# A change to a kernel

A Trainium2 kernel in Tile. Each change is traced through the code before it is run; then its result is given, and at the end why.

## The inputs

From the reference program:

~~~python
D_MODEL = 1024
BATCH = 1
SEQ = 1024
DEPTH = 1
CTX_LEN = 256
GRID_W = 64
LRU_WIDTH = 512
LRU_HEADS = 8
LRU_HEAD_DIM = LRU_WIDTH // LRU_HEADS
LRU_CONV_W = 4
LRU_CONV_LEFT = 2
LRU_C = 8.0
MLA_HEADS = 8
QK_NOPE_DIM = 64
QK_ROPE_DIM = 32
QK_HEAD_DIM = QK_NOPE_DIM + QK_ROPE_DIM
V_HEAD_DIM = 64
Q_LORA_RANK = 256
KV_LORA_RANK = 128
MLA_WIDTH = MLA_HEADS * V_HEAD_DIM
MLA_SCALE = QK_HEAD_DIM ** -0.5
ROPE_PAIRS_PER_AXIS = QK_ROPE_DIM // 4
ROPE_BASE = 10000.0
Q_BLOCK = 128
MIX_WIDTH = LRU_WIDTH + MLA_WIDTH
OFF_GATE = LRU_WIDTH
OFF_CQ = 2 * LRU_WIDTH
OFF_CKV = OFF_CQ + Q_LORA_RANK
OFF_KR = OFF_CKV + KV_LORA_RANK
IN_PROJ_WIDTH = OFF_KR + QK_ROPE_DIM
D_FF = 2816
FFN_CONV_W = 3
FFN_CONV_LEFT = 1
N_MOD = 6
NORM_EPS = 1e-6
kernel_name = "hybrid_rglru_mla_convffn_dit_layer"
~~~

The reference program's inputs, by name, type and shape:

~~~text
x: float32 [1, 1024, 1024]
c: float32 [1, 1024]
ctx: float32 [1, 256, 1024]
c_ctx: float32 [1024]
w_mod: float32 [1, 1024, 6144]
b_mod: float32 [1, 6144]
g_pre_mix: float32 [1, 1024]
g_post_mix: float32 [1, 1024]
g_pre_ffn: float32 [1, 1024]
g_post_ffn: float32 [1, 1024]
w_in: float32 [1, 1024, 1440]
lru_conv_w: float32 [1, 4, 512]
lru_conv_b: float32 [1, 512]
lru_w_a: float32 [1, 2, 8, 64, 64]
lru_b_a: float32 [1, 2, 512]
lru_w_x: float32 [1, 2, 8, 64, 64]
lru_b_x: float32 [1, 2, 512]
lru_lambda: float32 [1, 2, 512]
mla_g_q: float32 [1, 256]
mla_w_uq: float32 [1, 256, 768]
mla_g_kv: float32 [1, 128]
mla_w_ukv: float32 [1, 128, 1024]
w_out: float32 [1, 1024, 1024]
ffn_w_up: float32 [1, 1024, 5632]
ffn_conv_w: float32 [1, 3, 5632]
ffn_conv_b: float32 [1, 5632]
ffn_w_down: float32 [1, 2816, 1024]
~~~

## The kernel

This version passes the check below. Parts that the changes do not touch are left out, as marked.

~~~python
from contextlib import ExitStack
import concourse.bass as bass
import concourse.tile as tile
from concourse import mybir
from concourse._compat import with_exitstack
F32 = mybir.dt.float32
F32R = mybir.dt.float32r
AF = mybir.ActivationFunctionType
ALU = mybir.AluOpType
AX = mybir.AxisListType
PSUM = bass.MemoryType.PSUM
D = 1024
SEQ = 1024
CTX = 256
NTOK = SEQ + CTX
KC = 8
HEADS = 8
FF = 2816
EPS = 1e-6
TOKW = 416
_OFF = {}
_n = 0
# ... lines 23 to 26 left out
NPK = _n
@with_exitstack
def hybrid_layer_kernel(ctx: ExitStack, tc: tile.TileContext, A, out):
    nc = tc.nc
    V, S, G, T = nc.vector, nc.scalar, nc.gpsimd, nc.tensor
    cst = ctx.enter_context(tc.tile_pool(name="cst", bufs=1))
    sp_ = ctx.enter_context(tc.tile_pool(name="sp", bufs=4))
    lp = ctx.enter_context(tc.tile_pool(name="lp", bufs=30))
    wp = ctx.enter_context(tc.tile_pool(name="wp", bufs=5))
    rp_ctx = ExitStack()
    rp = rp_ctx.enter_context(tc.tile_pool(name="rp", bufs=12, reuse_waits="tile"))
    cnt = [0]
    def L(dt=F32, shape=(128, 1024)):
        cnt[0] += 1
        return lp.tile(list(shape), dt, tag="L", name=f"l{cnt[0]}")
    def W(dt=F32, shape=(128, 1024)):
        cnt[0] += 1
        return wp.tile(list(shape), dt, tag="W", name=f"w{cnt[0]}")
    def R(dt=F32, shape=(128, 1280)):
        cnt[0] += 1
        return rp.tile(list(shape), dt, tag="R", name=f"r{cnt[0]}")
    def C(shape, dt=F32):
        cnt[0] += 1
        return cst.tile(list(shape), dt, name=f"c{cnt[0]}")
    def f(ap):
        return ap.bitcast(F32)
    def copy(e, o, i):
        if e == "a":
            S.activation(o, i, AF.Copy)
        elif e == "v":
            V.tensor_copy(o, i)
        else:
            G.tensor_scalar(out=o, in0=i, scalar1=1.0, scalar2=1.0, op0=ALU.mult, op1=ALU.mult)
    def lo(e, o, src, hi):
        return (V if e == "v" else G).tensor_tensor(o, src, f(hi), ALU.subtract)
    def split(src, hi, lo_, eh, el):
        copy(eh, hi, src)
        return lo(el, lo_, src, hi)
    pk = C([128, NPK])
    nc.sync.dma_start(out=pk, in_=A["pk"])
    ident = C([128, 128])
    nc.sync.dma_start(out=ident, in_=A["ident"])
    ropet = C([128, 2, 8, 32])
    def P(name, i=0, n=None):
        o, w = _OFF[name]
        n = w - i if n is None else n
        return pk[:, o + i:o + i + n]
    def rstd_of(dst, ss, n, inv, eps=EPS):
        cnt[0] += 1
        vt = sp_.tile([128, 2, 10], F32, tag="rs", name=f"rs{cnt[0]}")
        v, t = vt[:, 0, 0:n], vt[:, 1, 0:n]
        V.tensor_scalar(out=v, in0=ss, scalar1=inv, scalar2=eps, op0=ALU.mult, op1=ALU.add)
        S.activation(t, v, AF.Sqrt)
        V.reciprocal(out=dst, in_=t)
        V.tensor_tensor(t, dst, dst, ALU.mult)
        V.scalar_tensor_tensor(out=t, in0=t, scalar=-0.5, in1=v, op0=ALU.mult, op1=ALU.mult)
        V.scalar_tensor_tensor(out=dst, in0=t, scalar=1.5, in1=dst, op0=ALU.add, op1=ALU.mult)
# ... lines 84 to 94 left out
    for h in range(2):
        V.tensor_tensor(sel2[:, h:h + 1], ident[:, 64 * h:64 * h + 1], ident[:, 64 * h + 32:64 * h + 33], ALU.add)
    tc_ms = ExitStack()
    tc_ms.enter_context(tc.manual_schedule())
    xt = {}
    ss = C([128, 10])
    rs = C([128, 10])
    def load_x(i, page=None):
        t = xt[i] = (page or W)()[:, :D]
        src = A["ctx"][i * 128:(i + 1) * 128, :] if i < 2 else A["x"][(i - 2) * 128:(i - 1) * 128, :]
        return nc.sync.dma_start(out=t, in_=src)
    pe_ctx = ExitStack()
    ps0 = pe_ctx.enter_context(tc.tile_pool(name="ps0", bufs=1, space=PSUM, reuse_waits="tile"))
    def bank0():
        cnt[0] += 1
        return ps0.tile([128, 512], F32, tag="q", name=f"q{cnt[0]}", bufs=4)
    def mod_raw(b, kp):
        raw = L(F32, (128, 2, 512))
        r = (b * 4 + kp) * 128
        nc.sync.dma_start(out=raw, in_=A["w_m1"][r:r + 128, :].rearrange("p (k n) -> p k n", k=2))
        return raw
    hhi, hlo = {}, {}
    def h_rng(hh, k, t0, n):
        if t0 >= SEQ:
            return hh["c", k // 4][:, k % 4, t0 - SEQ:t0 - SEQ + n]
        return hh[t0 // 512, k // 2][:, k % 2, t0 % 512:t0 % 512 + n]
    px_of = {}
    def h_squares(g):
        for i in (2 * g, 2 * g + 1):
            S.activation(L(), xt[i], AF.Square, accum_out=ss[:, i:i + 1])
    def h_norm(g, n=1):
        sl = slice(2 * g, 2 * (g + n))
        rstd_of(rs[:, sl], ss[:, sl], 2 * n, 1.0 / D)
        for i in range(2 * g, 2 * (g + n)):
            V.tensor_scalar(out=xt[i], in0=xt[i], scalar1=rs[:, i:i + 1], scalar2=None, op0=ALU.mult)
    def h_tr(g):
        px_of[g] = [bank0().rearrange("p (k n) -> p k n", k=2) for _ in range(4)]
        for i in (2 * g, 2 * g + 1):
            for k in range(8):
                T.transpose(px_of[g][k // 2][:, k % 2, (i % 2) * 128:(i % 2) * 128 + 128], xt[i][:, k * 128:(k + 1) * 128], ident)
    def h_tr01(b, gs=(0, 1)):
        if (0, b) not in px_of:
            px_of[0, b] = [bank0() for _ in range(2)]
        for j in range(2):
            k = 2 * b + j
            for g in gs:
                for i in (2 * g, 2 * g + 1):
                    T.transpose(px_of[0, b][j][:, i * 128:(i + 1) * 128], xt[i][:, k * 128:(k + 1) * 128], ident)
    def h_affine(e, o, src, k, s):
        if e == "a":
            S.activation(o, src, AF.Identity, scale=a1[:, k, s:s + 1], bias=s1[:, k, s:s + 1])
        else:
            V.tensor_scalar(out=o, in0=src, scalar1=a1[:, k, s:s + 1], scalar2=s1[:, k, s:s + 1], op0=ALU.mult, op1=ALU.add)
    tmp01 = {}
    def h_mod01(b, gs=(0, 1)):
        if b not in tmp01:
            tmp01[b] = L(F32, (128, 2, 512))
        for j in range(2):
            for g in gs:
                c = slice(g * 256, g * 256 + 256)
                h_affine('av'[g], tmp01[b][:, j, c], px_of[0, b][j][:, c], 2 * b + j, 1 - g)
    def h_split01(b, gs=(0, 1)):
        if b % 2 == 0 and 0 in gs:
            hhi["c", b // 2], hlo["c", b // 2] = L(F32R, (128, 4, 256)), L(F32R, (128, 4, 256))
        if 1 in gs:
            hhi[0, b], hlo[0, b] = L(F32R, (128, 2, 512)), L(F32R, (128, 2, 512))
        c = slice(2 * (b % 2), 2 * (b % 2) + 2)
        for g in gs:
            h_, l_ = (x["c", b // 2][:, c, :] if g == 0 else x[0, b][:, :, 0:256] for x in (hhi, hlo))
            split(tmp01[b][:, :, g * 256:g * 256 + 256], h_, l_, "g", "v")
    def h_mod(g):
# ... lines 166 to 173 left out
        for kp in range(4):
            if o == 0:
                hhi[half, kp], hlo[half, kp] = L(F32R, (128, 2, 512)), L(F32R, (128, 2, 512))
            src = tmps[kp // 2][:, 2 * (kp % 2):2 * (kp % 2) + 2, :]
            last = split(src, hhi[half, kp][:, :, o:o + 256], hlo[half, kp][:, :, o:o + 256], "g", "v")
        return last
    wtr, wt_hi, wt_lo = [], [], []
    def load_tok(i):
        t = R(F32, (128, 2, TOKW))
        nc.sync.dma_start(out=t, in_=A["w_tok"][:, i * 2 * TOKW:(i + 1) * 2 * TOKW].rearrange("p (k n) -> p k n", k=2))
        wtr.append(t)
    def split_tok(i):
        h_, l_ = R(F32R, (128, 2, TOKW)), R(F32R, (128, 2, TOKW))
        split(wtr[i], h_, l_, "g", "g")
        wt_hi.append(h_)
        wt_lo.append(l_)
# ... lines 190 to 192 left out
    def mod_copy(b):
        mrow[b] = L(F32, (128, 512))
        S.activation(mrow[b], mm.pop(b), AF.Copy)
    def mod_tr(b):
        mpt[b] = bank0()[:, 0:8].rearrange("p (k n) -> p k n", k=4)
        for m in range(4):
            T.matmul(mpt[b][:, m, :], mrow[b][:, m * 128:(m + 1) * 128], sel, start=True, stop=True)
    def mod_sum(b):
        t = C([128, 2, 2])
        c = slice(2 * b, 2 * b + 2)
        bsc, bsh, gpm = (p[:, :, None].to_broadcast([128, 2, 2]) for p in (P("bmod", 2 * b, 2), P("bmod", 8 + 2 * b, 2), P("gpm", 2 * b, 2)))
        V.tensor_tensor(t, mpt[b][:, 0:2], bsc, ALU.add)
        V.scalar_tensor_tensor(out=a1[:, c], in0=t, scalar=1.0, in1=gpm, op0=ALU.add, op1=ALU.mult)
        V.tensor_tensor(s1[:, c], mpt.pop(b)[:, 2:4], bsh, ALU.add)
# ... lines 207 to 213 left out
    def tok_mm(i, ks):
        t0 = SEQ + i * 128 if i < 2 else (i - 2) * 128
        if i not in po_of:
            po_of[i] = ps0.tile([128, TOKW], F32, tag="po", name=f"po{i}", bufs=4)
        po = po_of[i]
        for k in ks:
            a_hi, a_lo = h_rng(hhi, k, t0, 128), h_rng(hlo, k, t0, 128)
            b_hi, b_lo = wt_hi[k // 2][:, k % 2, :], wt_lo[k // 2][:, k % 2, :]
            T.matmul(po, a_hi, b_hi, start=(k == 0), stop=False)
            T.matmul(po, a_hi, b_lo, start=False, stop=False)
            T.matmul(po, a_lo, b_hi, start=False, stop=(k == 7))
    def tok_out(i):
        if i % 2 == 0:
            tokraw[i // 2] = L(F32, (128, 2, TOKW))
        raw = tokraw[i // 2][:, i % 2, :]
        S.activation(raw, po_of[i], AF.Copy)
        S.activation(junk[:, 0:256], raw[:, 0:256], AF.Square, accum_out=ssq[:, i:i + 1])
        S.activation(junk[:, 256:384], raw[:, 256:384], AF.Square, accum_out=ssk[:, i:i + 1])
    order = [(b, kp) for b in range(4) for kp in range(4)]
    pend = {}
    def fetch(n):
        if n < 16:
            pend[order[n]] = mod_raw(*order[n])
            if n % 4 == 1:
                load_tok(n // 4)
    def mod_mm(n):
        b, kp = order[n]
        if kp == 0:
            mm[b] = bank0()
        raw = pend.pop(order[n])
        for j in range(2):
            k = kp * 2 + j
            g = 32 * (k % 4)
            T.matmul(mm[b][g:g + 32, :], cs[:, k, :], raw[:, j, :], start=k < 4, stop=k >= 4, tile_position=(0, g))
    def tok01(i, b):
        tok_mm(i, (2 * b, 2 * b + 1))
# ... lines 250 to 309 left out
    for i in range(6, 9):
        load_x(i)
    nc.sync.dma_start(out=ropet, in_=A["rope"].rearrange("p (c t d) -> p c t d", c=2, t=8))
    split_tok(3)
    mod_sum(3)
# ... lines 315 to 328 left out
    gt_d = ctx.enter_context(tc.tile_pool(name="gtd", bufs=1, space=bass.MemoryType.DRAM)).tile([2, D], F32, name="gt")
    w2 = {}
    acc2 = {}
    def mod2_load(s):
        n, kp = divmod(s, 4)
        col = (2, 1, 0, 3)[n]
        w2[s] = R(), R()
        for j in range(2):
            k = 2 * kp + j
            nc.sync.dma_start(out=w2[s][j][:, :D], in_=A["w_mod"][k * 128:(k + 1) * 128, col * 1024:(col + 1) * 1024])
    def mod2_step(s):
        n, kp = divmod(s, 4)
# ... lines 341 to 345 left out
        for j in range(2):
            for h in range(2):
                g = 64 * h + 32 * j
                T.matmul(acc2[n][g:g + 32, :], cs[:, 2 * kp + j, :], ws_[j][:, h * 512:(h + 1) * 512], start=kp == 0, stop=kp == 3,
                         tile_position=(0, g))
        if kp == 3:
            mr = R()
            S.activation(mr[:, 0:512], acc2.pop(n), AF.Copy)
            po = ps_small()
            if n < 2:
                pt = po[:, 0:8].rearrange("p (m h) -> p m h", h=2)
                for m in range(4):
                    T.matmul(pt[:, m, :], mr[:, m * 128:(m + 1) * 128], sel2, start=True, stop=True)
                V.tensor_copy(mod2[:, n].rearrange("p (h m) -> p m h", h=2), pt)
            else:
                T.matmul(po[0:2, :], sel2, mr[:, 0:512], start=True, stop=True)
                r = 2 * (n - 2)
                rw, gr = (mr[0:2, 512 + 256 * x:768 + 256 * x] for x in range(2))
                for h in range(2):
                    c = slice(h * 256, (h + 1) * 256)
                    for x, q_ in ((rw, r), (gr, r + 1)):
                        nc.sync.dma_start(out=x, in_=A["rows"][q_:q_ + 1, :].rearrange("o (a b) -> (o a) b", a=2)[:, c])
                    V.tensor_tensor(rw, po[0:2, c], rw, ALU.add)
                    V.tensor_tensor(rw, rw, gr, ALU.mult)
                    nc.sync.dma_start(out=gt_d[n - 2:n - 1, :].rearrange("o (a b) -> (o a) b", a=2)[:, c], in_=rw)
    def gt_row(n, page):
        nc.sync.dma_start(out=page, in_=gt_d[n:n + 1, :].to_broadcast([128, D]))
        return page
    for g in range(2, 5):
# ... lines 375 to 386 left out
        tok_out(2 * g + 1)
    tc_ms.close()
    pe_ctx.close()
    pe_ctx = ExitStack()
    ps1 = pe_ctx.enter_context(tc.tile_pool(name="ps1", bufs=2, space=PSUM, reuse_waits="tile"))
    CH3 = ((0, 512), (512, 512), (1024, 256))
    def load_w(src):
        t = W()
        nc.sync.dma_start(out=t, in_=src)
        return t
    def prep_w(raw, eh, el):
        hi, lw = W(F32R), W(F32R)
        split(raw, hi, lw, eh, el)
        return hi, lw
    def proj(w, chunks, name):
        hi, lw = w
        po = ps1.tile([128, 1536], F32, tag="big", name=name, bufs=2)
        for k in range(8):
            wh, wl = hi[:, k * 128:(k + 1) * 128], lw[:, k * 128:(k + 1) * 128]
            for t0, n in chunks:
                T.matmul(po[:, t0:t0 + n], wh, h_rng(hhi, k, t0, n), start=(k == 0), stop=False)
            for t0, n in chunks:
                T.matmul(po[:, t0:t0 + n], wh, h_rng(hlo, k, t0, n), start=False, stop=False)
            for t0, n in chunks:
                T.matmul(po[:, t0:t0 + n], wl, h_rng(hhi, k, t0, n), start=False, stop=(k == 7))
        return po
    nl, sp, z, z2, q = (C([128, 8]) for _ in range(5))
    V.tensor_scalar(out=nl, in0=P("lam"), scalar1=-1.0, scalar2=None, op0=ALU.mult)
    V.tensor_tensor(z, nl, P("lam"), ALU.max)
    S.activation(z, z, AF.Exp, scale=-1.0)
    V.tensor_scalar(out=sp, in0=z, scalar1=2.0, scalar2=None, op0=ALU.add)
    V.reciprocal(out=sp, in_=sp)
    V.tensor_tensor(z, z, sp, ALU.mult)
    V.tensor_tensor(z2, z, z, ALU.mult)
    V.tensor_scalar(out=q, in0=z2, scalar1=1.0 / 15, scalar2=None, op0=ALU.mult)
    for d in (13, 11, 9, 7, 5, 3):
        V.scalar_tensor_tensor(out=q, in0=q, scalar=1.0 / d, in1=z2, op0=ALU.add, op1=ALU.mult)
    V.scalar_tensor_tensor(out=q, in0=q, scalar=1.0, in1=z, op0=ALU.add, op1=ALU.mult)
    V.tensor_scalar(out=nl, in0=nl, scalar1=0.0, scalar2=None, op0=ALU.max)
    V.scalar_tensor_tensor(out=sp, in0=q, scalar=2.0, in1=nl, op0=ALU.mult, op1=ALU.add)
    n8, p4 = (C([128, 8]) for _ in range(2))
    V.tensor_scalar(out=n8, in0=sp, scalar1=-8.0, scalar2=None, op0=ALU.mult)
    V.tensor_scalar(out=p4, in0=sp, scalar1=4.0, scalar2=None, op0=ALU.mult)
    wg = {}
    def load_wg(m):
        wg[m] = L(F32, (128, 4, 128))
        nc.sync.dma_start(out=wg[m], in_=A["wg"][:, m * 512:(m + 1) * 512].rearrange("p (i n) -> p i n", i=4))
    SEG = ((0, SEQ), (SEQ, CTX))
    xc = {}
    def conv(m, po):
        xr = R()
        x = xc[m] = R()
        cw = [P("cw", m * 4 + k, 1) for k in range(4)]
        S.activation(xr, po[:, 0:NTOK], AF.Copy)
        S.activation(x, po[:, 0:NTOK], AF.Identity, scale=cw[2], bias=P("cb", m, 1))
        for o, n in SEG:
            for k, d in ((0, -2), (1, -1), (3, 1)):
                a, b = (o - d, o + n) if d < 0 else (o, o + n - d)
                V.scalar_tensor_tensor(out=x[:, a:b], in0=xr[:, a + d:b + d], scalar=cw[k], in1=x[:, a:b],
                                       op0=ALU.mult, op1=ALU.add)
    def gate(m, d, g):
        po = ps1.tile([128, 1536], F32, tag="big", name=f"pg{m}{d}{g}", bufs=2)
        for a, n in CH3:
            T.matmul(po[:, a:a + n], wg[m][:, d * 2 + g, :], xc[m][:, a:a + n], start=True, stop=True)
        r = R()
        S.activation(r, po[:, 0:NTOK], AF.Sigmoid, bias=P("bx" if g else "ba", d * 4 + m, 1))
        return r
    ysum = {}
    def gated(m, po):
        g = R()
        S.activation(g[:, :SEQ], po[:, :SEQ], AF.Gelu_apprx_tanh)
        V.tensor_tensor(ysum[m], ysum[m], g[:, :SEQ], ALU.mult)
    def gates(m):
        return [(gate(m, d, 0), gate(m, d, 1)) for d in range(2)]
    def coefs(m, ri):
        au = []
        for d in range(2):
            r, i = ri[d]
            c = slice(d * 4 + m, d * 4 + m + 1)
            a = R()
            S.activation(a, r, AF.Exp, scale=n8[:, c])
            S.activation(r, r, AF.Tanh, scale=p4[:, c])
            V.tensor_tensor(i, i, xc[m], ALU.mult)
            au.append((a, r, i))
        return au
    def scans(m, au):
        for a, b, h in au:
            S.activation(b, b, AF.Sqrt)
        hs = []
        for d in range(2):
            a, b, h = au[d]
            V.scalar_tensor_tensor(out=b, in0=a, scalar=1.0, in1=b, op0=ALU.add, op1=ALU.mult)
            V.tensor_tensor(h, b, h, ALU.mult)
            if d == 0:
                V.tensor_tensor_scan(out=h[:, SEQ:], data0=a[:, SEQ:], data1=h[:, SEQ:], initial=0.0, op0=ALU.mult, op1=ALU.add)
                V.tensor_tensor_scan(out=h[:, :SEQ], data0=a[:, :SEQ], data1=h[:, :SEQ], initial=h[:, NTOK - 1:NTOK],
                                     op0=ALU.mult, op1=ALU.add)
            else:
                V.tensor_tensor_scan(out=h[:, SEQ:][:, ::-1], data0=a[:, SEQ:][:, ::-1], data1=h[:, SEQ:][:, ::-1],
                                     initial=0.0, op0=ALU.mult, op1=ALU.add)
                V.tensor_tensor_scan(out=h[:, :SEQ][:, ::-1], data0=a[:, :SEQ][:, ::-1], data1=h[:, :SEQ][:, ::-1],
                                     initial=h[:, SEQ:SEQ + 1], op0=ALU.mult, op1=ALU.add)
            hs.append(h)
        ysum[m] = L()
        V.tensor_tensor(ysum[m], hs[0][:, :SEQ], hs[1][:, :SEQ], ALU.add)
    def rope(dst, src, cos, sin, t1, t2):
        V.tensor_tensor(t1, src, cos, ALU.mult)
        s_, n_, o_ = (x.rearrange("p t (r e d) -> p t r e d", r=2, e=2) for x in (src, sin, t2))
        for e in range(2):
            V.tensor_tensor(o_[:, :, :, e], s_[:, :, :, 1 - e], n_[:, :, :, e], ALU.mult)
        V.tensor_tensor(dst, t1, t2, ALU.add)
    def tok_of(i):
        i = i + 2 if i < 8 else i - 8
        return tokraw[i // 2][:, i % 2, :]
    kt1, kt2 = C([128, 2, 32]), C([128, 2, 32])
    kt = []
    def tok_norm():
        rstd_of(rsq, ssq, 10, 1.0 / 256)
        rstd_of(rsk, ssk, 10, 1.0 / 128)
        k_ = L(F32, (128, 10, 96))
        kt.append(k_)
        G.memset(k_[:, :, 0:64], 0.0)
        for p in range(5):
            raw = tokraw[p]
            for j in range(2):
                i = 2 * p + j
                V.tensor_scalar(out=raw[:, j, 256:384], in0=raw[:, j, 256:384], scalar1=rsk[:, i:i + 1], scalar2=None, op0=ALU.mult)
                if p:
                    V.tensor_scalar(out=raw[:, j, 0:256], in0=raw[:, j, 0:256], scalar1=rsq[:, i:i + 1], scalar2=None, op0=ALU.mult)
            if p == 0:
                V.tensor_copy(k_[:, 8:10, 64:96], raw[:, :, 384:416])
            else:
                t = 2 * (p - 1)
                rope(k_[:, t:t + 2, 64:96], raw[:, :, 384:416], ropet[:, 0, t:t + 2, :], ropet[:, 1, t:t + 2, :], kt1, kt2)
    ckl_ = []
    def ckv_t():
        hi, lw, cx = L(F32R), L(F32R), L(F32R, (128, 2, 256))
        ckl_.extend((hi, lw, cx))
        for c0, n in ((0, 4), (4, 4), (8, 2)):
            pt = ps1.tile([128, 512], F32, tag="sm", name=f"ck{c0}", bufs=2)
            for i in range(n):
                T.transpose(pt[:, i * 128:(i + 1) * 128], tok_of(c0 + i)[:, 256:384], ident)
            w = n * 128
            o = slice(c0 * 128, c0 * 128 + w)
            h_, l_ = (hi[:, o], lw[:, o]) if c0 < 8 else (cx[:, 0, :], cx[:, 1, :])
            S.activation(h_, pt[:, :w], AF.Copy, scale=P("gkv"))
            V.scalar_tensor_tensor(out=l_, in0=pt[:, :w], scalar=P("gkv"), in1=f(h_), op0=ALU.mult, op1=ALU.subtract)
    def ck(e, a, n):
        return ckl_[e][:, a:a + n] if a < SEQ else ckl_[2][:, e, a - SEQ:a - SEQ + n]
    def ps_small():
        cnt[0] += 1
        return ps1.tile([128, 512], F32, tag="sm", name=f"pm{cnt[0]}", bufs=2)
    order = list(range(8))
    after = {1: 0, 2: 1, 3: 2, 5: 3}
    ws = prep_w(load_w(A["w_fm"][0]), "a", "v")
    raw = load_w(A["w_fm"][1])
    STEPS2 = [range(3 * n, 3 * n + 3) if n < 4 else range(12 + 2 * (n - 4), 14 + 2 * (n - 4)) if n < 6 else () for n in range(8)]
    with tc.issue_after(last_x.ins), tc.issue_after(last_h.ins):
        mod2_load(0)
    for n, m in enumerate(order):
        po = proj(ws, CH3 if m < 4 else CH3[:2], f"pf{m}")
        if n < 7:
            ws = prep_w(raw, "a", "v")
            if n < 6:
                raw = load_w(A["w_fm"][order[n + 2]])
        for s_ in STEPS2[n]:
            mod2_step(s_)
        if m < 4:
            load_wg(m)
            conv(m, po)
        else:
            gated(m - 4, po)
        if m in after:
            au = coefs(after[m], gates(after[m]))
            if m == 5:
                tok_norm()
                ckv_t()
            scans(after[m], au)
        if m == 6:
            raw = load_w(A["w_ukv"])
            wkh, wkl = prep_w(raw, "a", "v")
    pe_ctx.close()
    pe_ctx = ExitStack()
    ps2 = pe_ctx.enter_context(tc.tile_pool(name="ps2", bufs=4, space=PSUM, reuse_waits="tile"))
    def PB(shape=(128, 1024)):
        cnt[0] += 1
        return ps2.tile(list(shape), F32, tag="b2", name=f"pb{cnt[0]}", bufs=4)
    wuq = []
    for k in range(2):
        raw = L(F32, (128, 768))
        nc.sync.dma_start(out=raw, in_=A["w_uq"][:, k * 768:(k + 1) * 768])
        h_, l_ = L(F32R, (128, 768)), L(F32R, (128, 768))
        split(raw, h_, l_, "g", "g")
        wuq.append((h_, l_))
    cqh, cql = [], []
    for k in range(2):
        pt = PB()
        for i in range(8):
            T.transpose(pt[:, i * 128:(i + 1) * 128], tok_of(i)[:, k * 128:(k + 1) * 128], ident)
        h_, l_ = L(F32R), L(F32R)
        S.activation(h_, pt, AF.Copy, scale=P("gq", k, 1))
        V.scalar_tensor_tensor(out=l_, in0=pt, scalar=P("gq", k, 1), in1=f(h_), op0=ALU.mult, op1=ALU.subtract)
        cqh.append(h_)
        cql.append(l_)
    vraw = {}
    def values(p):
        pv = PB((128, 2, 512))
        for j in range(2):
            t = (2 * p + j) * 128
            T.matmul(pv[:, j, :], ck(0, t, 128), wkh[:, 512:], start=True, stop=False)
            T.matmul(pv[:, j, :], ck(0, t, 128), wkl[:, 512:], start=False, stop=False)
            T.matmul(pv[:, j, :], ck(1, t, 128), wkh[:, 512:], start=False, stop=True)
        v = vraw[p] = L(F32, (128, 2, 512))
        copy("a" if p % 2 else "v", v, pv)
    kctx = L(F32, (128, 4, 256))
    kraw = {}
    def keys(p):
        pk_, pc = PB(), PB()
        m = slice(p * 128, (p + 1) * 128)
        for a, n in CH3:
            o = pk_[:, a:a + n] if a < SEQ else pc[:, 0:n]
            T.matmul(o, wkh[:, m], ck(0, a, n), start=True, stop=False)
            T.matmul(o, wkh[:, m], ck(1, a, n), start=False, stop=False)
            T.matmul(o, wkl[:, m], ck(0, a, n), start=False, stop=True)
        v = kraw[p] = L()
        copy("v", v, pk_)
        copy("a", kctx[:, p, :], pc[:, 0:256])
# ... lines 614 to 617 left out
    def queries(i):
# ... lines 619 to 621 left out
        else:
            pq = [ps3t.tile([128, 512], F32, tag="t", name=f"pq{i}{n}", bufs=3) for n in range(2)]
# ... lines 624 to 631 left out
        for n in range(2):
            S.activation(q.rearrange("p (n h) d -> p n (h d)", n=2)[:, n], pq[n][:, 0:384], AF.Copy, scale=-(96.0 ** -0.5))
        cs_, sn_ = (ropet[:, c, i, None, :].to_broadcast([128, 8, 32]) for c in range(2))
        rope(q[:, :, 64:96], q[:, :, 64:96], cs_, sn_, q1, q2)
    def q_trans(half, h):
        if half == 0:
            qt[h] = L()
        if half:
            e = "o" if h % 2 else "t"
            pt = ps3t.tile([128, 512], F32, tag=e, name=f"qt{h}", bufs=1 if h % 2 else 3)
        else:
            pt = PB()
        for j in range(4):
            T.transpose(pt[0:96, j * 128:(j + 1) * 128], qr[4 * half + j][:, h, :], ident)
        copy("a" if h % 2 else "v", qt[h][0:96, half * 512:(half + 1) * 512], pt[0:96, 0:512])
    KT = [(R(F32R), R(F32R)) for _ in range(2)]
    def k_rope():
        for c0, n in ((0, 8), (8, 2)):
            o, w = c0 * 128, n * 128
            pt = PB()
            for i in range(n):
                T.transpose(pt[0:96, i * 128:(i + 1) * 128], kt[0][:, c0 + i, :], ident)
            for kh, kl in KT:
                S.activation(kh[64:96, o:o + w], pt[64:96, :w], AF.Copy)
                V.tensor_tensor(kl[64:96, o:o + w], pt[64:96, :w], f(kh[64:96, o:o + w]), ALU.subtract)
    QH, VS = {}, {}
    kcx = ropet[0:64, 0].rearrange("p t d -> p (t d)")
    def prep_steps(h):
        kh, kl = KT[h % 2]
        p, r = h // 2, slice(64 * (h % 2), 64 * (h % 2) + 64)
        odd = h % 2 == 1
        src = {}
        def qh(a):
            if a == 0:
                QH[h] = (W(F32R), W(F32R))
            copy("a", QH[h][0][0:96, a:a + 512], qt[h][0:96, a:a + 512])
        def ql(a):
            lo("g", QH[h][1][0:96, a:a + 512], qt[h][0:96, a:a + 512], QH[h][0][0:96, a:a + 512])
        def k_():
            if odd:
                src["k"] = W()
                copy("g", src["k"][0:64, :], kraw[p][r])
                copy("g", kcx, kctx[r, p, :])
        def k_of(a, n):
            if a < SEQ:
                return (src["k"][0:64] if odd else kraw[p][r])[:, a:a + n]
            return kcx if odd else kctx[r, p, :]
        def kh_(a, n):
            copy("a", kh[0:64, a:a + n], k_of(a, n))
        def kl_(a, n):
            lo("g", kl[0:64, a:a + n], k_of(a, n), kh[0:64, a:a + n])
        def v_(ps, e):
            if h not in VS:
                VS[h] = R(F32R, (128, 5, 2, 128))
            for i in ps:
                x = vraw[i][:, :, h * 64:(h + 1) * 64]
                hi, lw = VS[h][:, i, :, 0:64], VS[h][:, i, :, 64:128]
                if e == "a":
                    copy("a", hi, x)
                else:
                    lo("g", lw, x, hi)
        (a0, n0), (a1_, n1), (a2_, n2) = CH3
        return [(lambda: qh(0), k_),
                (lambda: qh(512), lambda: ql(0)),
# ... lines 696 to 699 left out
                (lambda: v_((3, 4), "a"), lambda: v_((0, 1, 2), "g")),
                (lambda: None, lambda: v_((3, 4), "g"))]
    for p in range(5):
        values(p)
# ... lines 704 to 717 left out
    st0[1][1]()
    pe_ctx.close()
    pe_ctx = ExitStack()
    pe_r = ExitStack()
    ps3 = pe_ctx.enter_context(tc.tile_pool(name="ps3", bufs=4, space=PSUM, side="left", reuse_waits="tile"))
    ps3t = pe_r.enter_context(tc.tile_pool(name="ps3t", bufs=3, space=PSUM, side="right", reuse_waits="tile"))
    NT = 64
    sc, pt_, PH, OT, TP = {}, {}, {}, {}, {}
    ymla = {}
    CK = ((0, 512), (512, 512), (1024, 256))
    UN = ((0, 4), (4, 4), (8, 2))
    stat = C([128, 4, 8])
    def s_mm(i, c):
        h, t = divmod(i, 8)
        a, n = CK[c]
        ps = sc[i, c] = ps3.tile([128, 512], F32, tag="s", name=f"s{i}_{c}", bufs=4)
        q = slice(t * 128, (t + 1) * 128)
        (qh, ql), (kh, kl) = QH[h], KT[h % 2]
        T.matmul(ps[:, :n], qh[0:96, q], kh[0:96, a:a + n], start=True, stop=False)
        T.matmul(ps[:, :n], qh[0:96, q], kl[0:96, a:a + n], start=False, stop=False)
        T.matmul(ps[:, :n], ql[0:96, q], kh[0:96, a:a + n], start=False, stop=True)
    def s_min(i, c):
        V.tensor_reduce(out=stat[:, i % 4, c:c + 1], in_=sc[i, c][:, :CK[c][1]], op=ALU.min, axis=AX.X)
    def smax(i):
        V.tensor_reduce(out=stat[:, i % 4, 3:4], in_=stat[:, i % 4, 0:3], op=ALU.min, axis=AX.X)
    def exps(i, c):
        if c == 0:
            pt_[i] = R()
        a, n = CK[c]
        st = stat[:, i % 4, :]
        S.activation(pt_[i][:, a:a + n], sc.pop((i, c))[:, :n], AF.Exp, scale=-1.0, bias=st[:, 3:4],
                     accum_out=st[:, 4 + c:5 + c])
    def p_sum(i):
        V.tensor_reduce(out=stat[:, i % 4, 7:8], in_=stat[:, i % 4, 4:7], op=ALU.add, axis=AX.X)
    def p_rec(i):
        V.reciprocal(out=stat[:, i % 4, 7:8], in_=stat[:, i % 4, 7:8])
    def norm_p(i):
        p = pt_[i]
        for a, n in ((0, 512), (512, 768)):
            G.tensor_scalar(out=p[:, a:a + n], in0=p[:, a:a + n], scalar1=stat[:, i % 4, 7:8], scalar2=1.0,
                            op0=ALU.mult, op1=ALU.mult)
    def t_mm(i, u):
        c0, n = UN[u]
        ps = TP[i, u] = ps3t.tile([128, 4, 128], F32, tag="t", name=f"t{i}_{u}", bufs=3)
        for c in range(n):
            T.transpose(ps[:, c, :], pt_[i][:, (c0 + c) * 128:(c0 + c + 1) * 128], ident)
    def t_split(i, u):
        j, e = divmod(i, 2)
        n = UN[u][1]
        if (j, u) not in PH:
            if u < 2:
                PH[j, u] = (L(F32R, (128, 4, 256)), L(F32R, (128, 4, 256)))
            else:
                x = R(F32R, (128, 2, 2, 256))
                PH[j, u] = (x[:, 0], x[:, 1])
        hi, lw = (x[:, :, e * 128:(e + 1) * 128] for x in PH[j, u])
        ps = TP.pop((i, u))
        split(ps[:, 0:n, :], hi, lw, "a", "v")
    def pv(j, part):
        h = j // 4
        if part == 0:
            OT[j] = ps3t.tile([128, 256], F32, tag="o", name=f"o{j}", bufs=1)
        for c in range(5 * part, 5 * part + 5):
            u = min(c // 4, 2)
            hi, lw = (x[:, c - UN[u][0], :] for x in PH[j, u])
            v = VS[h][:, c // 2, c % 2, :]
            T.matmul(OT[j], v, hi, start=(c == 0), stop=False)
            T.matmul(OT[j], v, lw, start=False, stop=(c == 9))
    def y_of(j):
        h, q = j // 4, j % 4
        return ymla[h // 2][64 * (h % 2):64 * (h % 2) + 64, q * 256:(q + 1) * 256]
    def y_lo(j):
        if j % 8 == 0:
            ymla[j // 8] = L()
        S.activation(y_of(j), OT[j][64:128], AF.Copy)
    def y_hi(j):
        V.tensor_tensor(y_of(j), OT.pop(j)[0:64], y_of(j), ALU.add)
    wo = {}
    def wo_split(k, e):
        raw = W()
        nc.sync.dma_start(out=raw, in_=A["w_out"][k * 128:(k + 1) * 128, :])
        wo[k] = (L(F32R), L(F32R))
        for a in (0, 512):
            split(raw[:, a:a + 512], wo[k][0][:, a:a + 512], wo[k][1][:, a:a + 512], "a", e)
    def wo_steps():
        ks = ((0,), (), (1,), (2,), (), (3,), (4,), ())
        return [(lambda k=k: [wo_split(x, "g") for x in k], lambda: None) for k in ks]
    with tc.manual_schedule():
        steps = []
        for i in range(NT + 7):
            if i < NT and i % 8 == 0:
                steps = prep_steps(i // 8 + 1) if i // 8 + 1 < HEADS else wo_steps()
            todo = [i] if 8 <= i < NT else {2: (0,), 3: (1,), 4: (2,), 5: (3, 4), 6: (5, 6), 7: (7,)}.get(i, ())
            yj = (i - 6) // 2 if i % 2 == 0 and i >= 6 else None
            if i < NT:
                for c in range(3):
                    s_mm(i, c)
            if 1 <= i <= NT:
                exps(i - 1, 1)
            if yj is not None and yj < NT // 2:
                y_lo(yj)
            if i < NT:
                s_min(i, 0)
            if yj is not None and yj < NT // 2:
                y_hi(yj)
            if 3 <= i < NT + 3:
# ... lines 824 to 857 left out
            if 4 <= i < NT + 4:
                pv((i - 4) // 2, i % 2)
    pe_ctx.close()
    x1_d = ctx.enter_context(tc.tile_pool(name="x1d", bufs=1, space=bass.MemoryType.DRAM)).tile([SEQ, D], F32, name="x1")
    a2 = C([128, 8])
# ... lines 863 to 865 left out
    V.tensor_tensor(s2, mod2[:, 1, :], P("bmod", 24, 8), ALU.add)
    pe_r.close()
    pe_ctx = ExitStack()
    pe_r = ExitStack()
    ps4 = pe_ctx.enter_context(tc.tile_pool(name="ps4", bufs=2, space=PSUM, side="left", reuse_waits="tile"))
    ps4x = pe_r.enter_context(tc.tile_pool(name="ps4x", bufs=2, space=PSUM, side="right", reuse_waits="tile"))
    ysrc = [ysum[m] for m in range(4)] + [ymla[p] for p in range(4)]
    ssy, rsy, ssx, rsx = (C([128, 8]) for _ in range(4))
    BLK = {}
    def blk_split(name, src, c, eh, el):
        if name not in BLK:
            BLK[name] = [(L(F32R, (128, 2, 512)), L(F32R, (128, 2, 512))) for _ in range(2)]
        for p in range(2):
            split(src[:, 2 * p:2 * p + 2, :], BLK[name][p][0][:, :, c], BLK[name][p][1][:, :, c], eh, el)
    xn = {}
    yhl = {}
    def y_half(hf):
        for k in range(8):
            t = yhl[k] = R(F32R, (128, 2, 512))
            split(ysrc[k][:, hf * 512:(hf + 1) * 512], t[:, 0], t[:, 1], "a", "g" if hf and k % 2 else "v")
    def out_tile(i):
        po = ps4.tile([128, 1024], F32, tag="o", name=f"po{i}", bufs=2)
        t = slice((i % 4) * 128, (i % 4) * 128 + 128)
        for k in range(8):
            yh, yl = yhl[k][:, 0, t], yhl[k][:, 1, t]
            for w, st, en in ((yh, k == 0, False), (yl, False, k == 7)):
                for n in range(2):
                    T.matmul(po[:, n * 512:(n + 1) * 512], w, wo[k][0][:, n * 512:(n + 1) * 512], start=st, stop=en)
                if st or w is yh:
                    for n in range(2):
                        T.matmul(po[:, n * 512:(n + 1) * 512], w, wo[k][1][:, n * 512:(n + 1) * 512], start=False, stop=False)
        return po
    def resid(i, po):
        junk = R()[:, :D]
        c = slice(i, i + 1)
        xr = L()
        nc.sync.dma_start(out=xr, in_=A["x"][i * 128:(i + 1) * 128, :])
        sq = S.activation(junk, po, AF.Square, accum_out=ssy[:, c])
        rstd_of(rsy[:, c], ssy[:, c], 1, 1.0 / D)
        z = L()
        V.scalar_tensor_tensor(out=z, in0=po, scalar=rsy[:, c], in1=gt1, op0=ALU.mult, op1=ALU.mult)
        V.tensor_tensor(z, z, xr, ALU.add)
        nc.sync.dma_start(out=x1_d[i * 128:(i + 1) * 128, :], in_=z)
        S.activation(xr, z, AF.Square, accum_out=ssx[:, c])
        rstd_of(rsx[:, c], ssx[:, c], 1, 1.0 / D)
        V.tensor_scalar(out=xr, in0=z, scalar1=rsx[:, c], scalar2=None, op0=ALU.mult)
        xn[i] = xr
        return sq
    px_of2 = {}
    h2_d = ctx.enter_context(tc.tile_pool(name="h2d", bufs=1, space=bass.MemoryType.DRAM)).tile([512, D], F32, name="h2")
    def h2_tr(g):
        px_of2[g] = [ps4x.tile([128, 4, 256], F32, tag="px", name=f"qx{g}{q}", bufs=2) for q in range(2)]
        for i in (2 * g, 2 * g + 1):
            for k in range(8):
                T.transpose(px_of2[g][k // 4][:, k % 4, (i % 2) * 128:(i % 2) * 128 + 128], xn[i][:, k * 128:(k + 1) * 128], ident)
    def h2_rows(g, kq, page, na=2):
        tmp = page(F32, (128, 4, 256))
        for j in range(4):
            k = kq * 4 + j
            src = px_of2[g][kq][:, j, :]
            if j < na:
                S.activation(tmp[:, j, :], src, AF.Identity, scale=a2[:, k:k + 1], bias=s2[:, k:k + 1])
            else:
                V.tensor_scalar(out=tmp[:, j, :], in0=src, scalar1=a2[:, k:k + 1], scalar2=s2[:, k:k + 1],
                                op0=ALU.mult, op1=ALU.add)
        return tmp
    def h2_group(g):
        h2_tr(g)
        c = slice((g % 2) * 256, (g % 2) * 256 + 256)
        for kq in range(2):
            t = h2_rows(g, kq, R)
            nc.sync.dma_start(out=h2_d[(2 * g + kq) * 128:(2 * g + kq + 1) * 128, :].rearrange("p (k n) -> p k n", k=4), in_=t)
            blk_split("B21" if kq else "B11", t, c, "g", "v")
    y_half(0)
    for k in range(5, 8):
        wo_split(k, "g")
    for i in range(8):
        po = out_tile(i)
# ... lines 944 to 950 left out
        if i == 4:
            with tc.issue_after(sq.ins):
                raw0 = load_w(A["w_up"][0]), load_w(A["w_up"][FF // 128])
    rp_ctx.close()
    NP = FF // 128
    fp = ctx.enter_context(tc.tile_pool(name="fp", bufs=15, reuse_waits="tile"))
    pe_ctx.close()
    pe_ctx = ExitStack()
    ps5 = pe_ctx.enter_context(tc.tile_pool(name="ps5", bufs=4, space=PSUM, side="left", reuse_waits="tile"))
    def Fp(dt=F32, shape=(128, 1024)):
        cnt[0] += 1
        return fp.tile(list(shape), dt, tag="F", name=f"f{cnt[0]}")
    ps5r = []
    def bank(left):
        cnt[0] += 1
        left = left or not ps5r
        return (ps5 if left else ps5r[0]).tile([128, 512], F32, tag="ul" if left else "ur", name=f"b{cnt[0]}", bufs=4)
    def load_up(j):
        return load_w(A["w_up"][j]), load_w(A["w_up"][j + NP])
# ... lines 970 to 972 left out
        def two(a, b):
            h_, l_ = t[a, b] = Fp(F32R), Fp(F32R)
            o[a], o[b] = ((h_[:, x], l_[:, x]) for x in (lh, rh))
            return h_
        def hi_a():
            S.activation(two("A11", "A12"), u, AF.Copy)
        def lo_a():
            lo("v", t["A11", "A12"][1], u, t["A11", "A12"][0])
        def hi_22():
            t[0] = Fp(F32R)
            o["A22"] = t[0][:, lh], t[0][:, rh]
            S.activation(t[0][:, lh], g[:, rh], AF.Copy)
        def lo_22():
            lo("v", t[0][:, rh], g[:, rh], t[0][:, lh])
        def sums():
            es.tensor_tensor(g[:, rh], g[:, lh], g[:, rh], ALU.add)
            es.tensor_tensor(g[:, lh], u[:, lh], g[:, lh], ALU.subtract)
            es.tensor_tensor(u[:, lh], g[:, rh], u[:, lh], ALU.subtract)
            es.tensor_tensor(u[:, rh], u[:, rh], u[:, lh], ALU.subtract)
        def hi_u():
            S.activation(two("S2", "S4"), u, AF.Copy)
        def lo_u():
            lo("v", t["S2", "S4"][1], u, t["S2", "S4"][0])
        def hi_g():
            S.activation(two("S3", "S1"), g, AF.Copy)
        def lo_g():
            lo("v", t["S3", "S1"][1], g, t["S3", "S1"][0])
        return o, dict(hi_a=hi_a, lo_a=lo_a, hi_22=hi_22, lo_22=lo_22, sums=sums, hi_u=hi_u, lo_u=lo_u, hi_g=hi_g, lo_g=lo_g)
    nb = [0]
    def prod(*wb, mid=None):
        nb[0] += 1
        po = bank(nb[0] % 2)
# ... lines 1005 to 1014 left out
    act_d = ctx.enter_context(tc.tile_pool(name="actd", bufs=1, space=bass.MemoryType.DRAM)).tile([NP * 128, D], F32, name="act")
    lh, rh = slice(0, 512), slice(512, 1024)
    class Pair:
        def __init__(self, j, w=None):
            self.j, self.w, self.b = j, w, {}
        def p(self, n):
            a, b = {1: ("A11", "B11"), 2: ("A12", "B21"), 3: ("S4", "B22"), 4: ("A22", "T4"), 5: ("S1", "T1"),
                    6: ("S2", "T2"), 7: ("S3", "T3")}[n]
            self.b[n] = prod((self.w[a], b))
        def e1(self):
            self.e = Fp()
            S.activation(self.e[:, lh], self.b.pop(1), AF.Copy)
        def e2(self):
            self.u = Fp()
            V.tensor_tensor(self.u[:, lh], self.b.pop(2), self.e[:, lh], ALU.add)
        def e6(self):
            V.tensor_tensor(self.e[:, lh], self.b.pop(6), self.e[:, lh], ALU.add)
        def e7(self):
            V.tensor_tensor(self.e[:, rh], self.b.pop(7), self.e[:, lh], ALU.add)
        def e5(self):
            self.g = Fp()
            b = self.b.pop(5)
            V.tensor_tensor(self.g[:, rh], b, self.e[:, rh], ALU.add)
            V.tensor_tensor(self.e[:, lh], b, self.e[:, lh], ALU.add)
        def e4(self):
            V.tensor_tensor(self.g[:, lh], self.b.pop(4), self.e[:, rh], ALU.add)
        def e3(self):
            V.tensor_tensor(self.u[:, rh], self.b.pop(3), self.e[:, lh], ALU.add)
        def tap(self, g):
            j = self.j + g * NP
            x = L()
            if g:
                self.xg = x
            else:
                self.xu = x
            S.activation(x, self.g if g else self.u, AF.Identity, scale=P("fcw", j * 3 + 1, 1), bias=P("fcb", j, 1))
        def side(self, g, k):
            j = self.j + g * NP
            x, x0 = (self.xg, self.g) if g else (self.xu, self.u)
            a, b = (slice(1, D), slice(0, D - 1)) if k == 0 else (slice(0, D - 1), slice(1, D))
            V.scalar_tensor_tensor(out=x[:, a], in0=x0[:, b], scalar=P("fcw", j * 3 + k, 1), in1=x[:, a], op0=ALU.mult, op1=ALU.add)
        def silu(self):
            S.activation(self.xg, self.xg, AF.Silu)
        def gate(self):
            V.tensor_tensor(self.xg, self.xg, self.xu, ALU.mult)
            nc.sync.dma_start(out=act_d[self.j * 128:(self.j + 1) * 128, :], in_=self.xg)
    def cols(g):
        return slice((g % 2) * 256, (g % 2) * 256 + 256)
    tm = {}
    def rows(g):
        for kq in range(2):
            tm[g, kq] = h2_rows(g, kq, Fp, 4)
            blk_split("B22" if kq else "B12", tm[g, kq], cols(g), "a", "v")
    def h2_load(g, kq):
        t = Fp(F32, (128, 4, 256))
        r = (2 * (g - 2) + kq) * 128
        nc.sync.dma_start(out=t, in_=h2_d[r:r + 128, :].rearrange("p (k n) -> p k n", k=4))
        return t
    def t1_of(g):
        t = tm[g, 2]
        V.tensor_tensor(t, tm[g, 0], t, ALU.subtract)
        blk_split("T1", t, cols(g), "a", "v")
    def t2_of(g):
        t = tm[g, 2]
        V.tensor_tensor(t, tm[g, 1], t, ALU.subtract)
        blk_split("T2", t, cols(g), "a", "v")
    def t3_sum(g):
        V.tensor_tensor(tm[g, 0], tm[g, 1], tm[g, 0], ALU.subtract)
    def t4_sum(g):
        V.tensor_tensor(tm[g, 2], tm[g, 3], tm[g, 2], ALU.subtract)
    NK = NP // 2
    free = []
    def take(dt=F32R):
        k = free.pop(0)
        return {"L": L, "W": W, "F": Fp}[k](dt), k
    def give(*pages):
        free.extend(k for _, k in pages)
# ... lines 1092 to 1095 left out
    def ld(c, j, es=(0, 1)):
        if j not in blk[c]:
            blk[c][j] = take(F32)
        r = (j + NK if c > 2 else j) * 128
        x = rh if c in (2, 3) else lh
        for e in es:
            nc.sync.dma_start(out=blk[c][j][0][:, rh if e else lh], in_=(A["w_dn"] if e else act_d)[r:r + 128, x])
    def sums(n, j):
        b = {c: blk[c][j][0] for c in blk if j in blk[c]}
        o, x, y, op = {7: (2, 1, 2, (ALU.subtract, None)), 6: (2, 3, 2, (ALU.subtract, None)), 5: (1, 2, 1, (ALU.add, None)),
                       3: (2, 4, 2, (ALU.subtract, None)), 4: (2, 4, 2, (None, ALU.subtract))}.get(n, (0, 0, 0, (None, None)))
        if op[0]:
            V.tensor_tensor(b[o][:, lh], b[x][:, lh], b[y][:, lh], op[0])
        if n == 6:
            V.tensor_tensor(b[2][:, rh], b[1][:, rh], b[2][:, rh], ALU.add)
        elif n in (5, 7):
            V.tensor_tensor(b[o][:, rh], b[3][:, rh], b[2][:, rh], ALU.subtract)
        elif n == 4:
            V.tensor_tensor(b[2][:, rh], b[4][:, rh], b[2][:, rh], ALU.subtract)
# ... lines 1115 to 1131 left out
    CHAIN = {1: "a", 6: "a", 5: "a", 3: "a", 7: "b", 4: "b", 2: "c"}
# ... lines 1133 to 1147 left out
        po = dpo[CHAIN[n], t]
# ... lines 1149 to 1161 left out
    def dn_7(t):
        y = yt[4 + t][:, rh]
        V.tensor_tensor(y, dpo["b", t], y, ALU.add)
    with tc.manual_schedule():
# ... lines 1166 to 1197 left out
        ps5r.append(pe_r.enter_context(tc.tile_pool(name="ps5r", bufs=4, space=PSUM, side="right", reuse_waits="tile")))
# ... lines 1199 to 1225 left out
        for j in range(1, NP):
# ... lines 1227 to 1238 left out
            else:
                o, nxt = None, None
                def first(k):
                    free[:0] = "FF"
                    prep(1, k)
# ... lines 1244 to 1307 left out
        def x1_load(i):
            xo[i] = take(F32)[0]
            nc.sync.dma_start(out=xo[i], in_=x1_d[i * 128:(i + 1) * 128, :])
        ORDER = (1, 7, 6, 5, 3, 4, 2)
# ... lines 1312 to 1315 left out
        def square(i, a, acc, page):
            S.activation(page[0][:, a], yt[i][:, a], AF.Square, accum_out=acc[:, i:i + 1])
        for s_, (n, j) in enumerate(slots):
# ... lines 1319 to 1345 left out
            if n == 4 and j > 2:
                square(j - 3, rh, ssf, jk)
        def times_gt(e, i, a, o=None):
            e.tensor_tensor((o or yt[i])[:, a], yt[i][:, a], gt2[:, a], ALU.mult)
        def rstd(a, n):
            c = slice(a, a + n)
            if n == 1:
                rstd_of(rsf[:, c], ssl[:, c], n, 1.0 / D, epf[:, c])
                return
            V.tensor_tensor(ssl[:, c], ssl[:, c], ssf[:, c], ALU.add)
            rstd_of(rsf[:, c], ssl[:, c], n, 1.0 / D)
        def fin(i, parts=(slice(0, D),), yl=None):
            for a in parts:
                y = yl if yl is not None and a == lh else yt[i]
                V.scalar_tensor_tensor(out=xo[i][:, a], in0=y[:, a], scalar=rsf[:, i:i + 1], in1=xo[i][:, a], op0=ALU.mult, op1=ALU.add)
                nc.sync.dma_start(out=out[i * 128:(i + 1) * 128, a], in_=xo[i][:, a])
# ... lines 1362 to 1402 left out
    def fm(v, n):
        return np.ascontiguousarray(v.reshape(n, 128).T)
    pk = np.zeros((128, NPK), f32)
    def put(name, v):
        o, w = _OFF[name]
        pk[:, o:o + w] = v.reshape(128, w)
# ... lines 1409 to 1424 left out
    def tiles(w):
        n = w.shape[1] // 128
        return np.ascontiguousarray(w.reshape(8, 128, n, 128).transpose(2, 1, 0, 3)).reshape(n, 128, 1024)
    wg = np.zeros((128, 4, 2, 2, 128), f32)
# ... lines 1429 to 1435 left out
    row, col = (t // 64).astype(f32), (t % 64).astype(f32)
# ... lines 1437 to 1460 left out
def kernel(**inputs):
# ... lines 1462 to 1466 left out
    aps = {k: nc.dram_tensor(f"in_{k}", v.shape, mybir.dt.from_np(v.dtype), kind="ExternalInput").ap()
           for k, v in arrays.items()}
    o = nc.dram_tensor("out_y", (SEQ, D), F32, kind="ExternalOutput").ap()
# ... lines 1470 to 1474 left out
~~~

## The check

Each version is built for the chip and then run in the instruction-level simulator with its race detector on. The run must end, and the outputs must be finite and agree with the reference within bounds. A version can fail by a data race, a semaphore race, a deadlock, NaN or inf, wrong values, a read of memory that it has not written, or a refusal by the build. The simulator fills memory that was never written with NaN and refuses most reads of bytes that still belong to an earlier tile. Tile gives a tile its slot at its first write; tiles of one tag take their slots in the order in which the code first writes them, while other ready work may be reordered; a deadlock over slots is found when the kernel is built.

## Change 1, to the kernel above

~~~diff
--- before.py
+++ after.py
@@ -429,10 +429,15 @@
     V.tensor_scalar(out=p4, in0=sp, scalar1=4.0, scalar2=None, op0=ALU.mult)
     wg = {}
     def load_wg(m):
-        wg[m] = L(F32, (128, 4, 128))
-        nc.sync.dma_start(out=wg[m], in_=A["wg"][:, m * 512:(m + 1) * 512].rearrange("p (i n) -> p i n", i=4))
+        wg[m] = L(F32, (128, 2, 4, 64))
+        src = A["wg"][:, m * 512:(m + 1) * 512].rearrange("p (i n) -> p i n", i=4)
+        for x in range(2):
+            for b in (0, 64):
+                p = b ^ (64 * x)
+                nc.sync.dma_start(out=wg[m][p:p + 64, x], in_=src[b:b + 64, :, b:b + 64])
     SEG = ((0, SEQ), (SEQ, CTX))
-    xc = {}
+    xc, xcs = {}, {}
+    ctx_q = ExitStack()
     def conv(m, po):
         xr = R()
         x = xc[m] = R()
@@ -444,10 +449,22 @@
                 a, b = (o - d, o + n) if d < 0 else (o, o + n - d)
                 V.scalar_tensor_tensor(out=x[:, a:b], in0=xr[:, a + d:b + d], scalar=cw[k], in1=x[:, a:b],
                                        op0=ALU.mult, op1=ALU.add)
+        y = xcs[m] = R()
+        for p in (0, 64):
+            nc.sync.dma_start(out=y[64 - p:128 - p, :], in_=x[p:p + 64, :])
     def gate(m, d, g):
         po = ps1.tile([128, 1536], F32, tag="big", name=f"pg{m}{d}{g}", bufs=2)
-        for a, n in CH3:
-            T.matmul(po[:, a:a + n], wg[m][:, d * 2 + g, :], xc[m][:, a:a + n], start=True, stop=True)
+        first = None
+        for pieces in (((1, 512, 512), (0, 0, 512)), ((1, 1152, 128), (0, 1024, 128))):
+            for x, a, n in pieces:
+                for o in (0, 64):
+                    h = o ^ (64 * x)
+                    i = T.matmul(po[o:o + 64, a:a + n], wg[m][h:h + 64, x, d * 2 + g, :], (xcs if x else xc)[m][h:h + 64, a:a + n],
+                                 start=True, stop=True, tile_position=(h, o))
+                    if first is None:
+                        first = i
+                        ctx_q.enter_context(tc.issue_after(first.ins))
+        ctx_q.close()
         r = R()
         S.activation(r, po[:, 0:NTOK], AF.Sigmoid, bias=P("bx" if g else "ba", d * 4 + m, 1))
         return r
@@ -561,10 +578,13 @@
             if m == 5:
                 tok_norm()
                 ckv_t()
-            scans(after[m], au)
+                au3 = au
+            else:
+                scans(after[m], au)
         if m == 6:
             raw = load_w(A["w_ukv"])
             wkh, wkl = prep_w(raw, "a", "v")
+            scans(3, au3)
     pe_ctx.close()
     pe_ctx = ExitStack()
     ps2 = pe_ctx.enter_context(tc.tile_pool(name="ps2", bufs=4, space=PSUM, reuse_waits="tile"))
~~~

### Trace

1. The hunks in order.
- `load_wg`: `wg[m]` becomes (128, 2, 4, 64), tag "L", filled by four DMAs of 64×64 blocks.
- `xcs` and `ctx_q` are new names.
- `conv`: a new tile `y = xcs[m]`, tag "R", written by two SBUF-to-SBUF DMAs that swap the partition halves of `x`.
- `gate`: three 128×128 matmuls into `po` (tag "big", three banks) become eight 64×64 tiled matmuls, with `tc.issue_after(first.ins)`.
- Main loop: `scans(3, au3)` moves from m=5 to the end of m=6.

2. `wg` writes. `p = b ^ (64 * x)` gives (x,b,p) = (0,0,0), (0,64,64), (1,0,64), (1,64,0). Both x planes are written on all 128 partitions, each DMA a [64, 4, 64] block. Plane 1 holds head block b on the opposite half. The lines of `_layout` that fill `wg` are left out; it starts as `np.zeros((128, 4, 2, 2, 128))` and `LRU_HEAD_DIM` is 64, which fits two diagonal blocks per m.

3. `xcs` writes. p=0: `y[64:128] <- x[0:64]`; p=64: `y[0:64] <- x[64:128]`. All 128 partitions and 1280 columns are written, after the conv taps that write `x`. Both tiles are pool tiles and both accesses tracked.

4. Operand pairing in `gate`, `h = o ^ (64 * x)`.
- x=0, o=0: h=0, block 0 weights, `xc[0:64]`, output partitions 0-63.
- x=0, o=64: h=64, block 64 weights, `xc[64:128]`, output 64-127.
- x=1, o=0: h=64, `wg[64:128, 1]` came from b=0, `xcs[64:128]` is `x[0:64]`, output 0-63.
- x=1, o=64: h=0, `wg[0:64, 1]` came from b=64, `xcs[0:64]` is `x[64:128]`.

Every pairing is the right head. The Trainium skill, TensorE: Matmul & The Clock Gate, requires the row position to equal the operands' start partition and the column position the output's start partition; `tile_position=(h, o)` meets both.

5. Coverage and written-bits. Columns written: 512-1023, 0-511, 1152-1279, 1024-1151, each for both halves, which is the whole of `po[:, 0:NTOK]` that the Sigmoid reads. Each matmul has `start=True, stop=True`. A later start in bank 2 clears bits but no data, and nothing accumulates, so values survive.

6. Do two row tiles write one bank together? Banks within `po`: columns 0-511 bank 0, 512-1023 bank 1, 1024-1535 bank 2. Issue order, as (row h, partitions, bank, columns):
- M1: 64, 0-63, bank 1
- M2: 0, 64-127, bank 1
- M3: 0, 0-63, bank 0
- M4: 64, 64-127, bank 0
- M5: 64, 0-63, bank 2, 1152-1279
- M6: 0, 64-127, bank 2, 1152-1279
- M7: 0, 0-63, bank 2, 1024-1151
- M8: 64, 64-127, bank 2, 1024-1151

M1 and M2 share bank 1 on quadrants 0-1 against 2-3; M3 and M4 likewise in bank 0. These pairs are on disjoint quadrants. M5 and M7 differ: row tile 64 against row tile 0, both column position 0, both partitions 0-63 of bank 2, only the columns differ. M6 and M8 repeat it on partitions 64-127.

The Trainium skill, PSUM — Partial Sum Buffer, states that different row tiles may not use one bank at the same time, that software must synchronise them, and that two such writes of one tiling mode into one bank × quadrant raise the collision error; a different address in the same bank × quadrant still collides. M5 occupies array tile (64,0), M6 (0,64), M7 (0,0), M8 (64,64): four distinct tiles, which run concurrently, starting a few ns apart, while each streams 128 fp32 columns.

What orders M7 after the end of M5? `tc.issue_after(first.ins)` adds a NoSync edge to M1 only, which is queue order. M5 and M7 touch disjoint bytes, so no data dependency joins them, and Tile gives two TensorE instructions on one bank queue order only. In-order start and end does not prevent overlap. Reordering of M2-M8 cannot remove it either: all four array tiles are distinct and no wait separates M5 from M7. This is first reached at n=1, `gate(0, 0, 0)`, and recurs in all 16 calls.

7. `ctx_q`. `enter_context` runs once per call, `close()` runs before the Sigmoid, and an `ExitStack` can be reused after closing. The edge points backwards to M1, so it forms no cycle.

8. Does tag "R" (12 slots) still suffice? Live at `gates(0)`, m=1: `xc[0]`, `xcs[0]`, `xc[1]`, `xcs[1]` = 4. `xr` is released after the taps. Four gate outputs make 8. `xcs[0]` frees after the last gate matmul, which needs only "big" slots freed by Sigmoids already counted. Two `a` tiles: 9 with `xcs[0]` gone. Prefetched `w2` tiles add 2 if the hidden lines of `mod2_step` load one step ahead: 11. Those lines (341-345) are left out.

At m=3 the same pattern holds with `xc[2]`, `xc[3]`. At m=4: `xc[3]`, `xcs[3]`, `w2`, `g`, well under 12. At m=5: `gated(1)` takes `g`, freed once multiplied into `ysum[1]`, written at m=2. `au3` holds six tiles; `xc[3]` and `xcs[3]` free in `coefs` and `gates`.

At m=6: `STEPS2[6]` is empty, `gated(2)` takes one more, 7 in all, with `ysum[2]` written at m=3. The printed lines show no slot cycle.

9. Moved `scans(3, au3)`. It writes `ysum[3] = L()` at the end of m=6; the first read is `gated(3, po)` at m=7, afterwards. `au3` is bound at m=5, and `au` is not reassigned since 6 is not in `after`. Its "L" allocation now follows those of `tok_norm` and `ckv_t` as before, and no "L" tile is taken between. `prep_w` for `w_ukv` uses tag "W" and reads nothing from the scans. On ScalarE the Sqrt now follows Gelu and Copy, which changes only table loads.

10. Space. `wg[m]` is 2×4×64×4 = 2048 bytes per partition, as before; `xcs` uses an existing "R" slot; PSUM tags are unchanged. No growth.

11. Weighing. Data, coverage, operand positions and slots close in steps 2-5 and 7-10, the slot count with one hidden part. The fault left is step 6: M5 with M7 and M6 with M8 write bank 2 of `po` on the same quadrants from different row tiles with queue order only, on every schedule. The remaining doubt is whether the builder refuses or serialises such a pair. The forecast is a PSUM bank conflict at the first `gate` call.

Verdict before the run: it fails with a data race (chance of passing: 22 in 100).

### Result

The version failed with a data race.

~~~text
PsumBankConflict: PSUM bank conflict (core 0): PE WRITE(pg000_1121) and the earlier PE WRITE(pg000_1121) both use PSUM bank 2, partitions 0-31, and nothing orders them: the earlier instruction is PE instruction #541 and engine PE is only synchronized with PE instructions through #528. PSUM collision: two Tensor Engine matmuls from different row tiles (stationary operands at SBUF partitions 64 and 0, tiling mode 64x64) write the same PSUM bank quadrant (partitions 0-63 and 0-63) without ordering. The PE array runs different row tiles of one tiling mode concurrently; on trn2 this is NRT error 1004 (PSUM_COLLISION) at 4 or more fp32 columns per matmul and silently wrong sums at 1-2 columns.
Prior Instruction I-1126 :  PE Matmult out=[dt.float32@pg000_1121_set+1152:[[1536, 64], [1, 128]]] in=[dt.float32@r171_988_set+83072:[[1280, 64], [1, 128]], dt.float32@l168_973_set+33024:[[512, 64], [1, 64]]] start_tensor_calc=True stop_tensor_calc=True tile_size=(64, 64) tile_position=(64, 0) 
Current Instruction I-1128 :  PE Matmult wait:S[DVE_49]>=151 out=[dt.float32@pg000_1121_set+1024:[[1536, 64], [1, 128]]] in=[dt.float32@r170_979_set+1024:[[1280, 64], [1, 128]], dt.float32@l168_973_set:[[512, 64], [1, 64]]] start_tensor_calc=True stop_tensor_calc=True tile_size=(64, 64) tile_position=(0, 0) 
~~~

## Trying a fix

Step 6 found it: I-1126 is M5 (`pg000_1121_set+1152`, row tile 64) and I-1128 is M7 (`+1024`, row tile 0), both on partitions 0-63 of bank 2. With no spare bank in `ps1`, one row tile per half must write the bank; M6 and M8 share the cure.

~~~diff
--- before.py
+++ after.py
@@ -456,5 +456,5 @@
         po = ps1.tile([128, 1536], F32, tag="big", name=f"pg{m}{d}{g}", bufs=2)
         first = None
-        for pieces in (((1, 512, 512), (0, 0, 512)), ((1, 1152, 128), (0, 1024, 128))):
+        for pieces in (((1, 512, 512), (0, 0, 512)), ((0, 1024, 256),)):
             for x, a, n in pieces:
                 for o in (0, 64):
~~~

Bank 2 now gets two matmuls of 256 columns: row tile 0 on partitions 0-63 and row tile 64 on 64-127, so no quadrant meets two row tiles. Banks 0 and 1 already had that form and the simulator went past them. Columns 1024-1279 stay covered with the right heads, and no tile is added. The remaining risk is a later fault that the early stop hid, such as a race around `xcs` or the moved scans. Chance of passing: 86 in 100.

The patched version passed the check.

The pass confirms that the collision is gone and that no later fault shows in the simulator; the patched version was not run on a chip. The patch cures the fault and adds no wait. It gives up four array tiles at once on columns 1024-1279. "one row tile per half must write the bank" is too strong: a wait between M5 and M7 would also order them. The printed code shows no other place to mend.

## Why change 1 failed

The rule is in the Trainium skill, PSUM — Partial Sum Buffer: software must order writes from different row tiles of one tiling mode into one bank and quadrant. Untiled gate matmuls had protected these lines. By that rule a chip would report error 1004 (not run). After the patch two row tiles still share each bank on different quadrants; the vendor wording forbids this per bank, the measurement covers bank × quadrant, and the simulator pass does not settle it.

The trace in hindsight. The forecast was right, and step 6 decided it; its pairing, banks and columns hold. Its "no wait separates M5 from M7" holds for order, though I-1128 does carry a wait on DVE, which does not order it after M5. The result settles the doubt of step 11: the builder neither refused nor serialised the pair. M6 with M8 is the same fault on partitions 64-127, not named in the message, and absent from the patched version. Step 2 inferred block-diagonal weights without the left-out `_layout` lines, and step 8 guessed the `w2` prefetch in left-out lines of `mod2_step`; the patched version keeps those parts, so slots held when the kernel was built and values held in the simulator.

To carry over. When a matmul is split into PE row tiles, list for each matmul its row position, output partitions and PSUM bank, and look for two row positions of one tiling mode on one bank and quadrant with no wait that orders one after the other. Disjoint columns and queue order do not separate them.
